# A change to a kernel

A Trainium2 kernel in raw Bass. Each change is traced through the code before it is run; then its result is given, and at the end why.

## The inputs

From the reference program:

~~~python
D_MODEL = 1024
BATCH = 1
SEQ = 512
DEPTH = 1
CTX_LEN = 256
GRID_W = 64
EPS = 1e-6
DN_HEADS = 8
DN_DK = 128
DN_DV = 128
DN_QK = DN_HEADS * DN_DK
DN_V = DN_HEADS * DN_DV
DN_CONV = 3
DN_CHUNK = 64
ATTN_HEADS = 8
ATTN_KV_HEADS = 2
ATTN_GROUP = ATTN_HEADS // ATTN_KV_HEADS
ATTN_DH = 128
ATTN_Q = ATTN_HEADS * ATTN_DH
ATTN_KV = ATTN_KV_HEADS * ATTN_DH
Q_BLOCK = 128
ROPE_THETA = 10000.0
ROPE_FREQS = ATTN_DH // 4
FFN_HIDDEN = 2816
FFN_RES_WEIGHT = 0.5
N_MOD = 9
IN_SIZES = (2 * DN_QK + DN_V, DN_V, 4 * DN_HEADS, ATTN_Q, 2 * ATTN_KV, 2 * D_MODEL)
IN_W = 2 * DN_QK + DN_V + DN_V + 4 * DN_HEADS + ATTN_Q + 2 * ATTN_KV + 2 * D_MODEL
kernel_name = 'hybrid_deltanet_gqa_macaron_prefix_block'
_drawn_inputs = setup_inputs
def setup_inputs(seed: int = 0) -> dict:
    key = jax.random.key(seed)
    ks = jax.random.split(key, 28)
    f32 = jnp.float32
    def nrm(i, shape, std):
        return std * jax.random.normal(ks[i], shape, f32)
    def gain(i, shape):
        return 1.0 + 0.1 * jax.random.normal(ks[i], shape, f32)
    dt = jnp.exp(jax.random.uniform(ks[15], (DEPTH, 2, DN_HEADS), f32, math.log(1e-3), math.log(1e-1)))
    return {
        'x': nrm(0, (BATCH, SEQ, D_MODEL), 1.0),
        'c': nrm(1, (BATCH, D_MODEL), 1.0),
        'ctx': nrm(2, (BATCH, CTX_LEN, D_MODEL), 1.0),
        'c_ctx': nrm(3, (D_MODEL,), 1.0),
        'w_mod': nrm(4, (DEPTH, D_MODEL, N_MOD * D_MODEL), 0.5 * D_MODEL ** -0.5),
        'b_mod': nrm(5, (DEPTH, N_MOD * D_MODEL), 0.01),
        'ffn1_pre': gain(6, (DEPTH, D_MODEL)),
        'ffn1_post': gain(7, (DEPTH, D_MODEL)),
        'ffn1_w_gu': nrm(8, (DEPTH, D_MODEL, 2 * FFN_HIDDEN), D_MODEL ** -0.5),
        'ffn1_w_down': nrm(9, (DEPTH, FFN_HIDDEN, D_MODEL), FFN_HIDDEN ** -0.5),
        'mix_pre': gain(10, (DEPTH, D_MODEL)),
        'mix_post': gain(11, (DEPTH, D_MODEL)),
        'w_in': nrm(12, (DEPTH, D_MODEL, IN_W), D_MODEL ** -0.5),
        'dn_conv': nrm(13, (DEPTH, DN_CONV, 2 * DN_QK + DN_V), DN_CONV ** -0.5),
        'dn_a_log': jnp.log(jax.random.uniform(ks[14], (DEPTH, 2, DN_HEADS), f32, 1.0, 16.0)),
        'dn_dt_bias': dt + jnp.log(-jnp.expm1(-dt)),
        'dn_out_norm': gain(16, (DEPTH, DN_DV)),
        'w_dn_out': nrm(17, (DEPTH, DN_V, D_MODEL), DN_V ** -0.5),
        'attn_q_norm': gain(18, (DEPTH, ATTN_DH)),
        'attn_k_norm': gain(19, (DEPTH, ATTN_DH)),
        'w_attn_out': nrm(20, (DEPTH, ATTN_Q, D_MODEL), ATTN_Q ** -0.5),
        'w_out': nrm(21, (DEPTH, D_MODEL, D_MODEL), D_MODEL ** -0.5),
        'ffn2_pre': gain(22, (DEPTH, D_MODEL)),
        'ffn2_post': gain(23, (DEPTH, D_MODEL)),
        'ffn2_w_gu': nrm(24, (DEPTH, D_MODEL, 2 * FFN_HIDDEN), D_MODEL ** -0.5),
        'ffn2_w_down': nrm(25, (DEPTH, FFN_HIDDEN, D_MODEL), FFN_HIDDEN ** -0.5),
    }
def setup_inputs(seed=0):
    import zlib
    import numpy as np
    out = dict(_drawn_inputs(seed))
    spreads = {}
    factors = {'b_mod': 3.823,
     'ffn1_post': 3.426,
     'attn_q_norm': 8.0,
     'attn_k_norm': 8.0,
     'ffn2_pre': 2.87,
     'ffn2_post': 3.91,
     'dn_out_norm': 3.493}
    for name, (base, spread) in spreads.items():
        noise = np.random.default_rng([zlib.crc32(name.encode()), seed]).standard_normal(out[name].shape)
        drawn = base * np.exp(spread * noise) if base else spread * noise
        out[name] = jnp.asarray(drawn.astype(out[name].dtype))
    for name, factor in factors.items():
        out[name] = (out[name] * factor).astype(out[name].dtype)
    return out
~~~

## The kernel

This version passes the check below. Parts that the changes do not touch are left out, as marked.

~~~python
import numpy as np
import concourse.bass as bass
from concourse import mybir
from concourse.alu_op_type import AluOpType as ALU
from contextlib import ExitStack
ACT = mybir.ActivationFunctionType
AX = mybir.AxisListType
F32 = mybir.dt.float32
F32R = mybir.dt.float32r
P = 128
D = 1024
KT = D // P
CTX, SEQ = 256, 512
T = CTX + SEQ
NC_CTX, NC_X = CTX // P, SEQ // P
NCH = NC_CTX + NC_X
EPS = 1e-6
H = 8
HKV = 2
DH = 128
HID = 2816 // P
# ... lines 22 to 26 left out
B_Q = B_KV + 5
B_DN = B_Q + H
# ... lines 29 to 35 left out
V_BMOD = 48
# ... lines 37 to 39 left out
G_CONV, G_BETA, G_GC, G_BEG, G_KD, G_DCY = 0, 9, 21, 33, 45, 57
NG = 69
class Blk:
    def __init__(self, base, it, j):
        at = base + j
        self.n = at + it * 4
        self.raw = at % RING
        self.pair = at % 2
        self.turn = at // 2 + it * 2
        self.load = at // RING + it
        self.base, self.it, self.j = base, it, j
    def ahead(self, d):
        return Blk(self.base, self.it, self.j + d)
def build(nc, W, WMOD, XT, VEC, CONV, CA, CB, OUT, XS, stop=None, dbg=None):
    ctx = ExitStack()
    with ctx:
# ... lines 56 to 63 left out
        h_hi = at("h_hi", 32, [KT, T], F32R)
        h_lo = at("h_lo", 56, [KT, T], F32R)
# ... lines 66 to 71 left out
        gall = at("gall", 85, [H, NG])
        cb = at("cb", 87.5, [14 * P + 2 * SEQ])
        w_mod = at("w_mod", 87.5, [2, KT, P])
        ident, ones, tri_ge, tri_le, swap = (ca[:, i, :] for i in range(5))
# ... lines 76 to 113 left out
        d_t = at("d_t", 138, [2, NCH, P])
        d_r = at("d_r", 144, [2, NCH, P])
# ... lines 116 to 118 left out
        d_rs = at("d_rs", 168, [SEQ + T])
        d_at = at("d_at", 174, [2, NC_X, P])
        d_qd = at("d_qd", 178, [2, NC_X, P])
# ... lines 122 to 124 left out
        d_c = at("d_c", 188, [3, T + 2])
        d_up = at("d_up", 197.125, [T + 4])
        d_z = at("d_z", 200.25, [SEQ])
# ... lines 128 to 130 left out
        hc = at("hc", 206.25, [NG])
# ... lines 132 to 141 left out
        ps = ctx.enter_context(nc.psum_tensor("ps", [P, 8, 512], F32))
        S = {}
        def s(name):
            if name not in S:
                S[name] = sem(name)
            return S[name]
        w_loaded = [s(f"w_loaded{i}") for i in range(RING)]
        wmod_loaded = [s(f"wmod_loaded{i}") for i in range(2)]
        psum_read = [s(f"psum_read{i}") for i in range(2)]
        segs_all = [(0, CTX, 0), (CTX, T, 1)]
        segs_x = [(CTX, T, 1)]
        def bank(blk, seg):
            b = 2 * blk.pair + seg
            return ps[:, b, 0:(CTX, SEQ)[seg]]
# ... lines 156 to 160 left out
        def loop(eng, iters, body, peel=False):
            if iters - peel > 0:
                with eng.Fori(0, iters - peel, 1) as it:
                    body(it)
            if peel:
                body(iters - 1)
        def all_read(eng, blocks):
            for p_ in range(2):
                eng.wait_ge(psum_read[p_], (blocks + 1 - p_) // 2 + 1)
# ... lines 170 to 184 left out
        def _(sp):
# ... lines 186 to 188 left out
            sp.dma_start(gall[:, :, 0:9], CONV).then_inc(s("conv_loaded"), 16)
# ... lines 190 to 211 left out
        def _(g):
            g.sem_inc(psum_read[0], 1)
            g.sem_inc(psum_read[1], 1)
            g.sem_inc(s("g_ready"), 1)
            g.sem_inc(s("o_at"), 1)
            g.sem_inc(s("head_done"), 1)
# ... lines 218 to 244 left out
            g.wait_ge(s("o_at"), H + 1)
            g.memset(d_up[:], 0.0).then_inc(s("d_up0"), 1)
            def bc(x):
                return x.unsqueeze(2).to_broadcast([P, x.shape[1], P])
            def head(h):
                g.wait_ge(s("d_e1"), h * 2 + 2)
                g.tensor_tensor(d_t[:, 1], d_t[:, 1], bc(hc[:, G_BETA + 6:G_BETA + 12]), ALU.mult).then_inc(s("d_eb1"), 1)
                def level(lv):
                    g.tensor_tensor(d_s[lv % 2][:, 1], d_l[:, 1], masks[:, 1, lv, :].unsqueeze(1).to_broadcast([P, NCH, P]),
                                    ALU.mult).then_inc(s("lvl1"), 1)
# ... lines 255 to 257 left out
                for d in range(2):
                    g.wait_ge(s("d_am"), h * 2 + (d + 1))
                    tri = (tri_le, tri_ge)[d]
                    g.tensor_tensor(d_at[:, d], d_at[:, d], tri.unsqueeze(1).to_broadcast([P, NC_X, P]),
                                    ALU.mult).then_inc(s("d_at"), 1)
                for lv in range(2, LEVELS):
# ... lines 264 to 267 left out
                    if lv == 2:
                        for d in range(2):
                            g.wait_ge(s("d_qe"), h * 2 + (d + 1))
                            g.tensor_tensor(d_qd[:, d], d_qd[:, d],
                                            d_c[:, 0, CTX + 2:T + 2].rearrange("p (c n) -> p c n", c=NC_X),
                                            ALU.mult).then_inc(s("d_qd"), 1)
                        g.wait_ge(s("d_tokc"), h * 2 + 2)
                    if lv in (3, 4):
                        d = lv - 3
                        g.tensor_tensor(d_kd[:, d], d_ktok[:], bc(hc[:, G_KD + 6 * d:G_KD + 6 * d + 6]),
                                        ALU.mult).then_inc(s("d_kd"), 1)
                for d in range(2):
                    g.wait_ge(s(f"lvl{d}"), h * 7 + 7)
                    g.tensor_tensor(d_l[:, d], d_vtok[:], bc(hc[:, G_BETA + 6 * d:G_BETA + 6 * d + 6]),
                                    ALU.mult).then_inc(s("d_kbvb"), 1)
                g.wait_ge(s("sv_q"), h * 28 + 24)
                g.tensor_tensor(d_s[1][:, 1], d_ktok[:], bc(hc[:, G_BEG + 6:G_BEG + 12]), ALU.mult).then_inc(s("d_kbvb"), 1)
# ... lines 285 to 288 left out
            g.wait_ge(s("gemm_done"), B_OUT + KT)
# ... lines 290 to 292 left out
        def _(a):
            zero, one, eps, eps_q = (small[:, i:i + 1] for i in range(4))
            def split(b):
                a.wait_ge(w_loaded[b.raw], (b.load + 1) * 16)
                a.activation(w_hi[:, b.pair], raw[:, b.raw], ACT.Copy).then_inc(s("w_hi"), 1)
            def step(b):
                a.wait_ge(s("gemm_done"), b.n + 1)
                if not (isinstance(b.n, int) and b.n + 2 >= NBLK):
                    split(b.ahead(2))
            def read_out(b, dst, seg_list, func=ACT.Copy):
                for lo, hi, sg_ in seg_list:
                    last = a.activation(dst(lo, hi), bank(b, sg_), func)
                last.then_inc(psum_read[b.pair], 1)
            def sumsq(r, src, lo):
# ... lines 307 to 312 left out
                for l, h_, sg_ in segs:
                    last = a.activation(n_rs[:, l:h_], ps[:, 4 + sg_, 0:h_ - l], ACT.Ln, bias=eps, scale=1.0 / D)
                last.then_inc(s("ln_ready"), 1)
                a.wait_ge(s("ln_ready"), r + 1)
                a.activation(n_rs[:, lo:T], n_rs[:, lo:T], ACT.Exp, scale=-0.5).then_inc(s("rstd"), 1)
            def pre_norm(r, p, lo):
                sumsq(r, lambda k: X[:, k, lo:T], lo)
                mi = (0, 3, 6)[p]
                for k in range(KT):
                    a.wait_ge(s("nrm_ready"), KT * p + k + 1)
                    for l, h_, sg_ in (segs_all if lo == 0 else segs_x):
                        last = a.activation(h_hi[:, k, l:h_], n_t[:, k % 2, l:h_], ACT.Identity,
                                            bias=mod[:, 8 * mi + k, sg_:sg_ + 1], scale=drv[:, 2 * p, k, sg_:sg_ + 1])
                    last.then_inc(s("h_rounded"), 1)
# ... lines 327 to 333 stand in the diff
                            step(blk)
                            if j % 2 == 0:
                                read_out(blk, lambda l, h_: sg[:, l:h_], seg_list, ACT.Silu)
                            else:
                                a.wait_ge(psum_read[blk.pair], blk.turn + 2)
                                p_ = it * 2 + j // 2
                                a.activation(g_hi[:, bass.ds(p_, 1), lo:T].rearrange("p a n -> p (a n)"), gt[:, lo:T],
                                             ACT.Copy).then_inc(s("g_rounded"), 1)
                    def down(it):
                        for j in range(4):
                            blk = Blk(b, it, j)
                            step(blk)
# ... lines 346 to 352 stand in the diff
            split(Blk(0, 0, 0))
            split(Blk(0, 0, 1))
            a.wait_ge(s("x_loaded"), 16)
            pre_norm(0, 0, 0)
            ffn(0, B_FFN1, segs_all, False)
# ... lines 358 to 363 left out
            def item_norm(n, width):
                a.activation(a_sq[:, 0:width], a_raw[:, 0:width], ACT.Square).then_inc(s("at_sq"), 1)
                a.wait_ge(s("at_ss"), n + 1)
                if width == T:
                    a.activation(a_rs[:, 0:CTX], ps[:, 4, 0:CTX], ACT.Ln, bias=eps, scale=1.0 / DH)
                    a.activation(a_rs[:, CTX:T], ps[:, 5, 0:SEQ], ACT.Ln, bias=eps, scale=1.0 / DH).then_inc(s("at_ln"), 1)
                else:
                    a.activation(a_rs[:, 0:SEQ], ps[:, 4, 0:SEQ], ACT.Ln, bias=eps, scale=1.0 / DH).then_inc(s("at_ln"), 1)
                a.wait_ge(s("at_ln"), n + 1)
                a.activation(a_rs[:, 0:width], a_rs[:, 0:width], ACT.Exp, scale=-0.5).then_inc(s("at_rs"), 1)
            for j in range(2):
# ... lines 375 to 379 left out
                a.wait_ge(psum_read[blk.pair], blk.turn + 2)
                item_norm(j, T)
            for j in range(2, 4):
# ... lines 383 to 389 left out
                a.activation(a_v[:, :, j - 2, :].rearrange("p (b c) n -> p b c n", b=2),
                             ps[:, 6:8, 0:384].rearrange("p b (c n) -> p b c n", c=3), ACT.Copy).then_inc(s("at_vc"), 1)
# ... lines 392 to 394 left out
            a.wait_ge(psum_read[blk.pair], blk.turn + 2)
            a.activation(bt[0:16, 0, :], ba[0:16, :], ACT.Exp, scale=-1.0).then_inc(s("ba_e"), 1)
            a.activation(small[32:48, 8:9], vec[32:48, V_ALOG:V_ALOG + 1], ACT.Exp).then_inc(s("ba_e"), 1)
            a.wait_ge(s("ba_abs"), 2)
            a.activation(bt[32:48, 0, :], bt[32:48, 0, :], ACT.Exp, scale=-1.0).then_inc(s("ba_e"), 1)
# ... lines 400 to 402 left out
            a.activation(bgt[:, 1, :], bgt[:, 0, :], ACT.Exp).then_inc(s("ba_x"), 1)
# ... lines 404 to 408 left out
            a.activation(bgt[:, 2, :], bgt[:, 2, :], ACT.Exp).then_inc(s("ba_x"), 1)
            a.wait_ge(s("x_spilled"), 16)
            def q_rstd(n, sl):
                a.wait_ge(s("at_ss"), n + 3)
                a.activation(q_rs[sl], ps[:, 4 + sl, 0:SEQ], ACT.Ln, bias=eps, scale=1.0 / DH).then_inc(s("at_ln"), 1)
                a.wait_ge(s("at_ln"), n + 3)
                a.activation(q_rs[sl], q_rs[sl], ACT.Exp, scale=-0.5).then_inc(s("at_rs"), 1)
            def queries(it):
                for j in range(4):
# ... lines 418 to 421 left out
                    a.activation(q_raw[j % 2], bank(blk, 1), ACT.Copy).then_inc(psum_read[blk.pair], 1)
                    a.wait_ge(psum_read[blk.pair], blk.turn + 2)
# ... lines 424 to 428 left out
            a.wait_ge(s("gall"), 1)
            a.wait_ge(s("at_rot"), H + 2)
            def heads(it):
                a.wait_ge(s("o_at"), it * 4 + 1)
                a.activation(a_vc[:], a_v[:, :, bass.ds(it, 1), :].rearrange("p c a n -> p (c a) n"),
                             ACT.Copy).then_inc(s("at_vcur"), 1)
# ... lines 435 to 445 left out
                for i in range(16):
                    t = i % 4
                    a.wait_ge(s("at_max"), it * 16 + (i + 1))
                    a.activation(a_p[:, i % 2, :].rearrange("p (b n) -> p b n", b=2),
                                 ps[:, 4 + 2 * (i % 2):6 + 2 * (i % 2), 0:384],
                                 ACT.Exp, bias=a_m[:, 1, t:t + 1], scale=DH ** -0.5,
                                 accum_out=a_m[:, 2, t:t + 1]).then_inc(s("at_p"), 1)
                    if i:
                        evac_pt(i - 1)
                    if i >= 4 and t == 2:
                        out_head(i // 4 - 1)
                evac_pt(15)
                out_head(3)
# ... lines 459 to 503 stand in the diff
                        a.wait_ge(s("sv_q"), h * 28 + 4 * lv + gr + 1)
                        a.activation(d_q[:, d, 3 * hf:3 * hf + 3].rearrange("p c n -> p (c n)"), ps[:, 4 + gr, 0:384],
                                     ACT.Copy).then_inc(s("sv_qc"), 1)
                for gr in range(4):
                    d, hf = gr // 2, gr % 2
                    a.wait_ge(s("uw"), h * 4 + gr + 1)
                    a.activation(d_q[:, d, 3 * hf:3 * hf + 3].rearrange("p c n -> p (c n)"), ps[:, 4 + gr, 0:384],
                                 ACT.Copy).then_inc(s("u_c"), 1)
                a.wait_ge(s("sc_o"), h * 8 + 8)
                a.activation(d_o[:], ps[:, 0, :], ACT.Copy).then_inc(s("od_copy"), 1)
                a.wait_ge(s("od_sum"), h + 1)
                a.activation(d_sq[:, 0:SEQ], d_o[:], ACT.Square).then_inc(s("od_sq"), 1)
                a.wait_ge(s("od_ss"), h + 1)
                a.activation(d_rs[:, 0:SEQ], ps[:, 2, :], ACT.Ln, bias=eps, scale=1.0 / DH).then_inc(s("d_ln"), 1)
# ... lines 518 to 524 stand in the diff
            for src, dst in ((o_dn, odn_hi), (o_at, oat_hi)):
                a.activation(dst[:], src[:], ACT.Copy).then_inc(s("o_rounded"), 1)
            def merge(it):
                for j in range(4):
                    blk = Blk(B_MERGE, it, j)
                    step(blk)
                    dst = (m_a[:], m_s[:, 0, :], m_b[:], m_s[:, 1, :])[j]
# ... lines 532 to 535 left out
                    read_out(blk, lambda l, h_: dst, segs_x, ACT.Sigmoid if j % 2 else ACT.Copy)
                a.wait_ge(s("merged"), it + 2)
                a.activation(m_hi[:, bass.ds(it, 1), :].rearrange("p a n -> p (a n)"), m_b[:], ACT.Copy).then_inc(s("m_rounded"), 1)
# ... lines 539 to 544 left out
            a.wait_ge(s("gemm_done"), B_OUT)
# ... lines 546 to 554 left out
        def _(v):
            def split(b):
                v.wait_ge(s("w_hi"), b.n + 1)
                v.tensor_tensor(w_lo[:, b.pair], raw[:, b.raw], w_hi[:, b.pair].bitcast(F32), ALU.subtract)\
                 .then_inc(s("w_split"), 1)
            def step(b):
                if not (isinstance(b.n, int) and b.n + 2 >= NBLK):
                    split(b.ahead(2))
            def mod_out(u, slot):
                v.wait_ge(s("mod_mm"), u + 1)
                if isinstance(u, int):
                    dst, bias = mod[:, u, :], vec[:, V_BMOD + u:V_BMOD + u + 1]
                else:
                    dst = mod[:, bass.ds(u, 1), :].rearrange("p a c -> p (a c)")
                    bias = vec[:, bass.ds(u + V_BMOD, 1)]
                v.tensor_scalar(dst, ps[:, 6 + slot, 0:2], bias, None, ALU.add).then_inc(s("mod_out"), 1)
# ... lines 571 to 585 left out
            def pre_norm(r, p, lo):
# ... lines 587 to 596 left out
                for k in range(KT):
                    v.tensor_tensor(n_t[:, k % 2, lo:T], X[:, k, lo:T], n_rs[:, lo:T], ALU.mult).then_inc(s("nrm_ready"), 1)
# ... lines 599 to 610 left out
            def post_norm(r, p, lo):
                rstd(r, lo)
                v.wait_ge(s("h_ready"), KT * (p + 1))
                for k in range(KT):
                    if k >= 2:
                        v.wait_ge(s("x_new"), KT * p + k - 1)
                    v.tensor_tensor(n_t[:, k % 2, lo:T], Y[:, k, lo:T], n_rs[:, lo:T], ALU.mult).then_inc(s("yn"), 1)
                    v.wait_ge(s("yn"), KT * p + k + 1)
                    for l, h_, sg_ in (segs_all if lo == 0 else segs_x):
                        last = v.scalar_tensor_tensor(X[:, k, l:h_], n_t[:, k % 2, l:h_], drv[:, 2 * p + 1, k, sg_:sg_ + 1],
                                                      X[:, k, l:h_], ALU.mult, ALU.add)
                    last.then_inc(s("x_new"), 1)
                v.wait_ge(s("x_new"), KT * (p + 1))
            def ffn(i, b0, seg_list, peel_last, mod_from=None):
                lo = seg_list[0][0]
                u0 = mod_from
# ... lines 627 to 633 stand in the diff
                            step(blk)
                            if j % 2:
                                v.wait_ge(s("gemm_done"), blk.n + 1)
                                v.wait_ge(psum_read[1 - blk.pair], blk.ahead(-1).turn + 2)
                                v.wait_ge(s("g_ready"), it * 2 + (pairs + hid + j // 2 + 1))
                                for l, h_, sg_ in seg_list:
                                    last = v.tensor_tensor(gt[:, l:h_], sg[:, l:h_], bank(blk, sg_), ALU.mult)
                                last.then_inc(psum_read[blk.pair], 1)
                                p_ = it * 2 + j // 2
                                v.wait_ge(s("g_rounded"), it * 2 + (pairs + hid + j // 2 + 1))
                                v.tensor_tensor(g_lo[:, bass.ds(p_, 1), lo:T].rearrange("p a n -> p (a n)"), gt[:, lo:T],
                                                g_hi[:, bass.ds(p_, 1), lo:T].rearrange("p a n -> p (a n)").bitcast(F32),
                                                ALU.subtract).then_inc(s("g_ready"), 1)
                            if u0 is not None:
                                mod_out(it * 4 + (u0 + j), j % 2)
                    def down(it, b=b, c=c, u0=u0):
                        for j in range(4):
                            blk = Blk(b, it, j)
                            step(blk)
                            if c:
                                v.wait_ge(s("gemm_done"), blk.n + 1)
                                yk = Y[:, bass.ds(it * 4 + j, 1), :].rearrange("p a n -> p (a n)")
                                for l, h_, sg_ in seg_list:
                                    last = v.tensor_tensor(yk[:, l:h_], yk[:, l:h_], bank(blk, sg_), ALU.add)
                                last.then_inc(psum_read[blk.pair], 1)
                            if u0 is not None and j % 2:
# ... lines 660 to 666 stand in the diff
            zero, one, eps, eps_q = (small[:, i:i + 1] for i in range(4))
            v.memset(zero, 0.0)
            v.memset(one, 1.0)
            v.memset(eps, EPS)
            v.memset(eps_q, EPS * DH).then_inc(s("small_set"), 1)
            v.wait_ge(s("tables_loaded"), 16)
            split(Blk(0, 0, 0))
            split(Blk(0, 0, 1))
# ... lines 675 to 679 left out
            loop(v, 7, mod_pair_out)
# ... lines 681 to 696 left out
            def item(n, width, gain, dst_x, dst_c=None, bufs=(a_raw, a_rs, a_n), bk=6):
# ... lines 698 to 708 left out
                v.tensor_tensor(a_t2[:], ps[:, bk, :], rope_s, ALU.mult).then_inc(s("at_t2"), 1)
# ... lines 710 to 719 left out
            v.wait_ge(psum_read[blk.pair], blk.turn + 2)
# ... lines 721 to 723 left out
            v.scalar_tensor_tensor(bt[32:48, 0, :], ba[32:48, :], -1.0, ba[32:48, :], ALU.mult, ALU.max).then_inc(s("ba_abs"), 1)
# ... lines 725 to 731 left out
            v.tensor_scalar(bx[32:48, :], bt[32:48, 1, :], small[32:48, 8:9], -1.0, ALU.mult, ALU.mult).then_inc(s("ba_bx"), 1)
# ... lines 733 to 758 left out
            last.then_inc(s("gall"), 1)
# ... lines 760 to 771 left out
            def heads(it):
# ... lines 773 to 779 left out
                for i in range(16):
# ... lines 781 to 785 left out
                    v.tensor_scalar(a_m[:, 1, t:t + 1], a_m[:, 0, t:t + 1], -DH ** -0.5, None, ALU.mult)\
# ... lines 787 to 789 left out
                normalise(15)
            loop(v, 2, heads)
            if stop == "at":
                return
            def bc(x):
# ... lines 795 to 807 stand in the diff
                    c = d_c[:, j, lo:]
                    tap = [hc[:, 3 * j + i:3 * j + i + 1] for i in range(3)]
                    v.tensor_scalar(c, d_up[:, lo:lo + n], tap[0], None, ALU.mult).then_inc(s("tap"), 1)
                    v.wait_ge(s("tap"), h * 6 + 2 * j + 1)
# ... lines 812 to 832 stand in the diff
                    v.tensor_tensor(d_s[lv % 2][:, 0], d_l[:, 0], masks[:, 0, lv, :].unsqueeze(1).to_broadcast([P, NCH, P]),
                                    ALU.mult).then_inc(s("lvl0"), 1)
                for d in range(2):
                    v.wait_ge(s(f"d_eb{d}"), h + 1)
                    v.wait_ge(s("d_kk"), h + 1)
                    v.tensor_tensor(d_l[:, d].rearrange("p (b c) n -> p b (c n)", b=2),
                                    d_t[:, d].rearrange("p (b c) n -> p b (c n)", b=2), ps[:, 4:6, 0:384], ALU.mult)\
                     .then_inc(s("d_l"), 1)
                v.wait_ge(s("d_l"), h * 2 + 1)
                level(0)
                for d in range(2):
# ... lines 844 to 849 stand in the diff
                level(1)
                for gr in range(4):
                    d, hf = gr // 2, gr % 2
                    v.wait_ge(s("sv_q"), h * 28 + gr + 1)
                    v.tensor_tensor(d_r[:, d, 3 * hf:3 * hf + 3], ident.unsqueeze(1).to_broadcast([P, 3, P]),
                                    ps[:, 4 + gr, 0:384].rearrange("p (c n) -> p c n", c=3), ALU.subtract)\
# ... lines 856 to 858 left out
                for lv in range(1, LEVELS):
                    for gr in range(4):
                        d, hf = gr // 2, gr % 2
                        v.wait_ge(s("sv_d"), h * 24 + 4 * (lv - 1) + gr + 1)
                        r_ = half(d_r[:, d, 3 * hf:3 * hf + 3], lv, 1 - d)
# ... lines 864 to 866 left out
                        v.tensor_tensor(r_, r_, halves(ps[:, 4 + gr, 0:192], lv), ALU.subtract).then_inc(s("sv_r"), 1)
                    if lv + 2 < LEVELS:
                        level(lv + 2)
                    elif lv == LEVELS - 2:
                        v.wait_ge(s("d_tokc"), h * 2 + 2)
                        v.tensor_tensor(d_s[1][:, 0], d_ktok[:], bc(hc[:, G_BEG:G_BEG + 6]), ALU.mult).then_inc(s("d_kb0"), 1)
# ... lines 873 to 878 left out
                for t in range(NCH):
                    for d in range(2):
                        c = ORDER[d][t]
                        if t:
                            v.wait_ge(s("sc_w"), h * 10 + 2 * (t - 1) + d + 1)
                            v.tensor_tensor(d_vn[:, d], d_q[:, d, c], ps[:, 4 + d, 0:P], ALU.subtract).then_inc(s("sc_v"), 1)
                    if t < NCH - 1:
                        for d in range(2):
                            c = ORDER[d][t]
                            v.wait_ge(s("sc_s"), h * 10 + 2 * t + d + 1)
                            if t == 0:
                                v.tensor_copy(d_st[:, d], ps[:, 6 + d, 0:P]).then_inc(s("sc_st"), 1)
# ... lines 891 to 896 stand in the diff
                v.scalar_tensor_tensor(d_o[:], d_o[:], vec[:, V_DN:V_DN + 1], d_rs[:, 0:SEQ], ALU.mult, ALU.mult)\
                 .then_inc(s("od_v"), 1)
# ... lines 899 to 905 stand in the diff
                v.wait_ge(s("o_rounded"), i + 1)
                v.tensor_tensor(lo[:], src[:], hi[:].bitcast(F32), ALU.subtract).then_inc(s("o_split"), 1)
            v.wait_ge(s("o_split"), 2)
            v.sem_inc(s("merged"), 1)
            def merge(it):
                for j in range(4):
                    blk = Blk(B_MERGE, it, j)
                    step(blk)
                    if j % 2:
                        v.wait_ge(psum_read[blk.pair], blk.turn + 2)
                        v.wait_ge(psum_read[1 - blk.pair], blk.ahead(-1).turn + 2)
                        m = (m_a, m_b)[j // 2]
                        v.tensor_tensor(m[:], m[:], m_s[:, j // 2, :], ALU.mult).then_inc(s("gated"), 1)
# ... lines 919 to 935 left out
        def _(pe):
            def mm(out, lhsT, rhs, start=True, stop=True):
                return pe.matmul(out, lhsT, rhs, start=start, stop=stop)
            def gemm(b, hi, lo, seg_list, kt=KT, off=0, ready=None):
                pe.wait_ge(s("w_split"), b.n + 1)
                pe.wait_ge(psum_read[b.pair], b.turn + 1)
                for k in range(kt):
                    if ready is not None:
                        pe.wait_ge(s("h_ready"), ready + k + 1)
                    for i, (w, x) in enumerate(((w_hi, hi), (w_hi, lo), (w_lo, hi))):
                        for l, h_, sg_ in seg_list:
                            last = mm(bank(b, sg_), w[:, b.pair, k, :], x[:, k, l - off:h_ - off],
                                      k == 0 and i == 0, k == kt - 1 and i == 2)
                last.then_inc(s("gemm_done"), 1)
# ... lines 950 to 997 left out
            for j in range(2):
# ... lines 999 to 1001 left out
                mm(ps[:, 5, 0:SEQ], ones, a_sq[:, CTX:T]).then_inc(s("at_ss"), 1)
# ... lines 1003 to 1005 left out
                mm(ps[:, 6, :], swap, a_n[:, 0:SEQ]).then_inc(s("at_swap"), 1)
            pe.wait_ge(s("at_rot"), 2)
            for j in range(2, 4):
                blk = Blk(B_KV, 0, j)
                gemm(blk, h_hi, h_lo, segs_all)
                pe.wait_ge(psum_read[blk.pair], blk.turn + 2)
# ... lines 1012 to 1025 left out
            mm(ps[:, 6, 96:192], ones, bg[:, :, 32:48]).then_inc(s("ba_sum"), 1)
            pe.wait_ge(s("ba_x"), 3)
            def queries(it):
                def q_sum(j):
                    n = it * 4 + j
                    pe.wait_ge(s("at_sq"), n + 3)
                    mm(ps[:, 4 + j % 2, :], ones, q_sq[j % 2]).then_inc(s("at_ss"), 1)
                def q_swap(j):
                    n = it * 4 + j
                    pe.wait_ge(s("at_nrm"), n + 3)
                    mm(ps[:, 6 + j % 2, :], swap, q_n[j % 2]).then_inc(s("at_swap"), 1)
# ... lines 1037 to 1046 left out
            pe.wait_ge(s("at_rot"), H + 2)
            def heads(it):
# ... lines 1049 to 1061 left out
                for i in range(16):
# ... lines 1063 to 1066 left out
                    for c in range(NCH):
                        last = pe.transpose(ps[:, c // 3, P * (c % 3):P * (c % 3) + P],
                                            a_p[:, i % 2, P * c:P * c + P], ident)
# ... lines 1070 to 1072 left out
                    if t == 3:
# ... lines 1074 to 1077 left out
                            pe.wait_ge(s("o_at"), it * 4 + j)
                        for c in range(NCH):
                            last = mm(ps[:, 2 + j % 2, :], a_vc[:, c], a_pt[j % 2][:, c], c == 0, c == NCH - 1)
                        last.then_inc(s("at_pv"), 1)
            loop(pe, 2, heads)
# ... lines 1083 to 1118 stand in the diff
                    d, hf = gr // 2, gr % 2
                    pe.wait_ge(s(f"lvl{d}"), h * 7 + 1)
# ... lines 1121 to 1127 stand in the diff
                        pe.wait_ge(s(f"lvl{d}"), h * 7 + lv + 1)
                        pe.wait_ge(s("sv_r"), h * 28 + 4 * (lv - 1) + gr + 1)
                        for i in range(3):
                            last = mm(ps[:, 4 + gr, P * i:P * i + P], d_s[lv % 2][:, d, 3 * hf + i], d_r[:, d, 3 * hf + i])
                        last.then_inc(s("sv_q"), 1)
                    for gr in range(4):
                        d, hf = gr // 2, gr % 2
                        pe.wait_ge(s("sv_qc"), h * 24 + 4 * (lv - 1) + gr + 1)
                        q3, t3 = (half(x[:, d, 3 * hf:3 * hf + 3], lv, o) for x, o in ((d_q, 1 - d), (d_t, d)))
                        for i in range(3):
                            last = mm(ps[:, 4 + gr, 64 * i:64 * i + 64], d_t[:, d, 3 * hf + i], q3[:, i])
# ... lines 1139 to 1155 left out
                pe.wait_ge(s("d_qd"), h * 2 + 2)
                pe.wait_ge(s("d_at"), h * 2 + 2)
                for t in range(NCH):
                    if t:
                        for d in range(2):
                            pe.wait_ge(s("sc_st"), h * 10 + 2 * (t - 1) + d + 1)
                            mm(ps[:, 4 + d, 0:P], d_t[:, d, ORDER[d][t]], d_st[:, d]).then_inc(s("sc_w"), 1)
                    for d in range(2):
                        c = ORDER[d][t]
                        vn = d_q[:, d, c]
                        if t:
                            vn = d_vn[:, d]
                            if c >= NC_CTX:
                                mm(ps[:, d, P * (c - NC_CTX):P * (c - NC_CTX) + P], d_st[:, d], d_qd[:, d, c - NC_CTX], True, False)
                            pe.wait_ge(s("sc_v"), h * 10 + 2 * (t - 1) + d + 1)
                        if t < NCH - 1:
                            mm(ps[:, 6 + d, 0:P], d_kd[:, d, c], vn).then_inc(s("sc_s"), 1)
# ... lines 1173 to 1181 stand in the diff
            def merge(it):
                for j in range(4):
                    hi, lo, off = ((odn_hi, odn_lo, CTX), (h_hi, h_lo, 0), (oat_hi, oat_lo, CTX), (h_hi, h_lo, 0))[j]
                    gemm(Blk(B_MERGE, it, j), hi, lo, segs_x, off=off)
            loop(pe, KT, merge)
            pe.wait_ge(s("m_ready"), KT)
            def out_proj(it):
                for j in range(4):
                    gemm(Blk(B_OUT, it, j), m_hi, m_lo, segs_x, off=CTX)
            loop(pe, KT // 4, out_proj)
# ... lines 1192 to 1226 left out
def _ffn_blocks(w_gu, w_down):
    gu = _tiles(w_gu)
    out, hid = [], 0
    for n in FCH:
        pair = np.stack([gu[hid:hid + n], gu[HID + hid:HID + hid + n]], 1)
# ... lines 1232 to 1234 left out
def layout(i):
# ... lines 1236 to 1255 left out
    conv = i["dn_conv"][0].reshape(3, 3, H, P).transpose(3, 2, 1, 0).reshape(P, H, 9)
# ... lines 1257 to 1270 left out
~~~

## The check

Each version is built for the chip and then run in the instruction-level simulator with its race detector on. The run must end, and the outputs must be finite and agree with the reference within bounds. A version can fail by a data race, a semaphore race, a deadlock, NaN or inf, wrong values, a read of memory that it has not written, or a refusal by the build. The simulator fills memory that was never written with NaN and refuses most reads of bytes that still belong to an earlier tile.

## Change 1, to the kernel above

~~~diff
--- before.py
+++ after.py
@@ -327,7 +327,7 @@
             def ffn(i, b0, seg_list, peel_last):
                 lo = seg_list[0][0]
                 for kind, b, n, c, hid in ffn_parts(b0):
-                    last_part = peel_last and kind == "down" and c == 2
+                    lastpart = peel_last and kind == "down" and c == 2
                     def up(it):
                         for j in range(4):
                             blk = Blk(b, it, j)
@@ -346,7 +346,7 @@
                             if c == 0:
                                 read_out(blk, lambda l, h_: Y[:, bass.ds(it * 4 + j, 1), l:h_].rearrange("p a n -> p (a n)"),
                                          seg_list)
-                    loop(a, n // 4, up if kind == "up" else down, last_part)
+                    loop(a, n // 4, up if kind == "up" else down, lastpart)
             a.wait_ge(s("small_set"), 1)
             a.wait_ge(s("tables_loaded"), 16)
             a.activation(silc[:], vec[:, V_C:V_C + 2 * KT].rearrange("p (k c) -> p k c", c=2), ACT.Silu).then_inc(s("silc"), 1)
@@ -459,45 +459,51 @@
             loop(a, 2, heads)
             if stop == "at":
                 return
-            def dn_head(h):
+            def take(b):
+                a.wait_ge(s("gemm_done"), b.n + 1)
+                if b.j:
+                    a.wait_ge(s("conv"), b.it * 3 + b.j)
+                    a.activation(d_up[:, 1:CTX + 1], bank(b, 0), ACT.Copy)
+                a.activation(d_up[:, CTX + 3:T + 3], bank(b, 1), ACT.Copy).then_inc(psum_read[b.pair], 1)
+                split(b.ahead(2))
+            def dn_head(h, final):
                 b = [Blk(B_DN, h, j) for j in range(4)]
-                step(b[0])
-                a.wait_ge(s("head_done"), h + 1)
-                a.activation(d_up[:, CTX + 3:T + 3], bank(b[0], 1), ACT.Copy).then_inc(psum_read[b[0].pair], 1)
-                for j in (1, 2):
-                    step(b[j])
-                    a.wait_ge(s("conv"), h * 3 + j)
-                    a.activation(d_up[:, 1:CTX + 1], bank(b[j], 0), ACT.Copy)
-                    a.activation(d_up[:, CTX + 3:T + 3], bank(b[j], 1), ACT.Copy).then_inc(psum_read[b[j].pair], 1)
-                step(b[3])
-                a.activation(d_z[:], bank(b[3], 1), ACT.Silu).then_inc(psum_read[b[3].pair], 1)
-                a.activation(d_c[:, 0, CTX + 2:], d_c[:, 0, CTX + 2:], ACT.Silu)
-                a.activation(d_c[:, 1, 0:CTX], d_c[:, 1, 0:CTX], ACT.Silu)
-                a.activation(d_c[:, 1, CTX + 2:], d_c[:, 1, CTX + 2:], ACT.Silu).then_inc(s("d_silu"), 1)
-                a.wait_ge(s("conv"), h * 3 + 3)
-                a.activation(d_c[:, 2, :], d_c[:, 2, :], ACT.Silu).then_inc(s("d_silu"), 1)
-                a.wait_ge(s("d_silu"), h * 2 + 1)
+                take(b[0])
+                for d in range(2):
+                    a.wait_ge(s("d_mn"), h * 4 + 2 * d + 1)
+                    a.activation(d_t[:, d], d_t[:, d], ACT.Exp).then_inc(s("d_e1"), 1)
+                    a.wait_ge(s("d_mn"), h * 4 + 2 * d + 2)
+                    a.activation(d_r[:, d, 0:NC_X], d_r[:, d, 0:NC_X], ACT.Exp, scale=-1.0).then_inc(s("d_e2"), 1)
+                    a.activation(d_qd[:, d, 0], ps[:, 4 + 2 * d, 2 * P:3 * P], ACT.Exp)
+                    a.activation(d_qd[:, d, 1:NC_X].rearrange("p c n -> p (c n)"), ps[:, 5 + 2 * d, 0:384], ACT.Exp)\
+                     .then_inc(s("d_qe"), 1)
+                take(b[1])
+                a.activation(d_c[:, 0, CTX + 2:], d_c[:, 0, CTX + 2:], ACT.Silu).then_inc(s("d_silu"), 1)
+                a.wait_ge(s("d_silu"), h * 3 + 1)
                 a.activation(d_sq[:, 0:SEQ], d_c[:, 0, CTX + 2:], ACT.Square)
+                a.wait_ge(s("conv"), h * 3 + 2)
+                a.activation(d_c[:, 1, :], d_c[:, 1, :], ACT.Silu).then_inc(s("d_silu"), 1)
+                a.wait_ge(s("d_silu"), h * 3 + 2)
                 a.activation(d_sq[:, SEQ:SEQ + CTX], d_c[:, 1, 0:CTX], ACT.Square)
                 a.activation(d_sq[:, SEQ + CTX:], d_c[:, 1, CTX + 2:], ACT.Square).then_inc(s("d_sq"), 1)
+                take(b[2])
                 a.wait_ge(s("d_ss"), h + 1)
                 a.activation(d_rs[:, 0:SEQ], ps[:, 4, :], ACT.Ln, bias=eps_q, scale=float(DH))
                 a.activation(d_rs[:, SEQ:SEQ + CTX], ps[:, 5, 0:CTX], ACT.Ln, bias=eps)
                 a.activation(d_rs[:, SEQ + CTX:], ps[:, 6, :], ACT.Ln, bias=eps).then_inc(s("d_ln"), 1)
                 a.wait_ge(s("d_ln"), h * 2 + 1)
                 a.activation(d_rs[:], d_rs[:], ACT.Exp, scale=-0.5).then_inc(s("d_rstd"), 1)
+                a.wait_ge(s("conv"), h * 3 + 3)
+                a.activation(d_c[:, 2, :], d_c[:, 2, :], ACT.Silu).then_inc(s("d_silu"), 1)
+                a.wait_ge(s("gemm_done"), b[3].n + 1)
+                a.wait_ge(s("head_done"), h + 1)
+                a.activation(d_z[:], bank(b[3], 1), ACT.Silu).then_inc(psum_read[b[3].pair], 1)
                 for i, dst in enumerate((d_ktok, d_vtok)):
                     a.wait_ge(s("d_tok"), h * 2 + (i + 1))
-                    a.activation(dst[:].rearrange("p (b c) n -> p b (c n)", b=2), ps[:, 2 * i:2 * i + 2, 0:384], ACT.Copy)\
+                    a.activation(dst[:].rearrange("p (b c) n -> p b (c n)", b=2), ps[:, 2 - 2 * i:4 - 2 * i, 0:384], ACT.Copy)\
                      .then_inc(s("d_tokc"), 1)
-                for d in range(2):
-                    a.wait_ge(s("d_mn"), h * 4 + 2 * d + 1)
-                    a.activation(d_t[:, d], d_t[:, d], ACT.Exp).then_inc(s("d_e1"), 1)
-                    a.wait_ge(s("d_mn"), h * 4 + 2 * d + 2)
-                    a.activation(d_r[:, d, 0:NC_X], d_r[:, d, 0:NC_X], ACT.Exp, scale=-1.0).then_inc(s("d_e2"), 1)
-                    a.activation(d_qd[:, d, 0], ps[:, 2 * d, 2 * P:3 * P], ACT.Exp)
-                    a.activation(d_qd[:, d, 1:NC_X].rearrange("p c n -> p (c n)"), ps[:, 2 * d + 1, 0:384], ACT.Exp)\
-                     .then_inc(s("d_qe"), 1)
+                    if i == 0:
+                        split(b[3].ahead(2))
                 for lv in range(1, LEVELS):
                     for gr in range(4):
                         d, hf = gr // 2, gr % 2
@@ -518,7 +524,9 @@
                 a.wait_ge(s("d_ln"), h * 2 + 2)
                 a.activation(d_rs[:, 0:SEQ], d_rs[:, 0:SEQ], ACT.Exp, scale=-0.5).then_inc(s("od_rstd"), 1)
             a.wait_ge(s("d_up0"), 1)
-            loop(a, H, dn_head)
+            with a.Fori(0, H - 1, 1) as h:
+                dn_head(h, False)
+            dn_head(H - 1, True)
             if stop == "dn":
                 return
             a.wait_ge(s("head_done"), H + 1)
@@ -627,7 +635,7 @@
                 pairs = i * HID
                 ys = 2 * KT * i
                 for kind, b, n, c, hid in ffn_parts(b0):
-                    last_part = peel_last and kind == "down" and c == 2
+                    lastpart = peel_last and kind == "down" and c == 2
                     def up(it, b=b, hid=hid, u0=u0):
                         for j in range(4):
                             blk = Blk(b, it, j)
@@ -660,7 +668,7 @@
                                 mod_out(it * 2 + (u0 + j // 2), j // 2)
                     if kind == "down" and c:
                         all_read(v, b - 2 * FCH[c])
-                    loop(v, n // 4, up if kind == "up" else down, last_part)
+                    loop(v, n // 4, up if kind == "up" else down, lastpart)
                     if u0 is not None:
                         u0 += n if kind == "up" else n // 2
                 all_read(v, b0 + N_FFN)
@@ -795,13 +803,11 @@
                 return x.unsqueeze(2).to_broadcast([P, x.shape[1], P])
             v.wait_ge(s("gall"), 1)
             v.wait_ge(s("d_up0"), 1)
-            def dn_head(h):
+            def tables(h):
+                v.tensor_copy(hc[:], gall[:, bass.ds(h, 1), :].rearrange("p a n -> p (a n)")).then_inc(s("hc"), 1)
+            def dn_head(h, final):
                 b = [Blk(B_DN, h, j) for j in range(4)]
-                v.wait_ge(s("head_done"), h + 1)
-                v.tensor_copy(hc[:], gall[:, bass.ds(h, 1), :].rearrange("p a n -> p (a n)")).then_inc(s("hc"), 1)
-                v.wait_ge(s("hc"), h + 1)
-                for j in range(3):
-                    step(b[j])
+                def conv(j):
                     v.wait_ge(psum_read[b[j].pair], b[j].turn + 2)
                     lo = CTX + 2 if j == 0 else 0
                     n = T + 2 - lo
@@ -812,21 +818,25 @@
                     v.scalar_tensor_tensor(c, d_up[:, lo + 1:lo + 1 + n], tap[1], c, ALU.mult, ALU.add).then_inc(s("tap"), 1)
                     v.wait_ge(s("tap"), h * 6 + 2 * j + 2)
                     v.scalar_tensor_tensor(c, d_up[:, lo + 2:lo + 2 + n], tap[2], c, ALU.mult, ALU.add).then_inc(s("conv"), 1)
-                step(b[3])
-                v.wait_ge(s("d_rstd"), h + 1)
-                v.tensor_tensor(d_c[:, 0, CTX + 2:], d_c[:, 0, CTX + 2:], d_rs[:, 0:SEQ], ALU.mult)
-                v.tensor_tensor(d_c[:, 1, 0:CTX], d_c[:, 1, 0:CTX], d_rs[:, SEQ:SEQ + CTX], ALU.mult)
-                v.tensor_tensor(d_c[:, 1, CTX + 2:], d_c[:, 1, CTX + 2:], d_rs[:, SEQ + CTX:], ALU.mult).then_inc(s("d_qk"), 1)
+                    step(b[j])
+                v.wait_ge(s("hc"), h + 1)
+                conv(0)
                 for d in range(2):
                     v.wait_ge(s("d_row"), h * 2 + (d + 1))
                     v.tensor_tensor(d_q[:, d].rearrange("p (b c) n -> p b c n", b=2),
                                     hc[:, G_GC + 6 * d:G_GC + 6 * d + 6].rearrange("p (b c) -> p b c", b=2)
                                     .unsqueeze(3).to_broadcast([P, 2, 3, P]),
-                                    ps[:, 2 * d:2 * d + 2, 0:384].rearrange("p b (c n) -> p b c n", c=3), ALU.subtract)\
+                                    ps[:, 4 + 2 * d:6 + 2 * d, 0:384].rearrange("p b (c n) -> p b c n", c=3), ALU.subtract)\
                      .then_inc(s("d_diff"), 1)
                     v.wait_ge(s("d_diff"), h * 2 + (d + 1))
                     v.tensor_scalar(d_t[:, d], d_q[:, d], 0.0, None, ALU.min).then_inc(s("d_mn"), 1)
                     v.tensor_scalar(d_r[:, d, 0:NC_X], d_q[:, d, NC_CTX:], 0.0, None, ALU.max).then_inc(s("d_mn"), 1)
+                conv(1)
+                conv(2)
+                v.wait_ge(s("d_rstd"), h + 1)
+                v.tensor_tensor(d_c[:, 1, 0:CTX], d_c[:, 1, 0:CTX], d_rs[:, SEQ:SEQ + CTX], ALU.mult)
+                v.tensor_tensor(d_c[:, 1, CTX + 2:], d_c[:, 1, CTX + 2:], d_rs[:, SEQ + CTX:], ALU.mult).then_inc(s("d_qk"), 1)
+                v.tensor_tensor(d_c[:, 0, CTX + 2:], d_c[:, 0, CTX + 2:], d_rs[:, 0:SEQ], ALU.mult).then_inc(s("d_qk"), 1)
                 v.wait_ge(s("d_e1"), h * 2 + 1)
                 v.tensor_tensor(d_t[:, 0], d_t[:, 0], bc(hc[:, G_BETA:G_BETA + 6]), ALU.mult).then_inc(s("d_eb0"), 1)
                 def level(lv):
@@ -844,6 +854,7 @@
                     v.wait_ge(s("d_e2"), h * 2 + (d + 1))
                     v.tensor_tensor(d_at[:, d].rearrange("p c n -> p (c n)"), d_r[:, d, 0:NC_X].rearrange("p c n -> p (c n)"),
                                     ps[:, 6, :], ALU.mult).then_inc(s("d_am"), 1)
+                step(b[3])
                 for d in range(2):
                     v.wait_ge(s(f"lvl{d}"), h * 7 + 1)
                     v.tensor_tensor(d_t[:, d], ident.unsqueeze(1).to_broadcast([P, NCH, P]), d_s[0][:, d], ALU.subtract)
@@ -891,6 +902,9 @@
                             else:
                                 v.scalar_tensor_tensor(d_st[:, d], d_st[:, d], hc[:, G_DCY + 6 * d + c:G_DCY + 6 * d + c + 1],
                                                        ps[:, 6 + d, 0:P], ALU.mult, ALU.add).then_inc(s("sc_st"), 1)
+                if not final:
+                    v.wait_ge(s("sc_st"), h * 10 + 10)
+                    tables(h + 1)
                 v.wait_ge(s("od_copy"), h + 1)
                 v.tensor_tensor(d_o[:], d_o[:], ps[:, 1, :], ALU.add).then_inc(s("od_sum"), 1)
                 v.wait_ge(s("od_rstd"), h + 1)
@@ -899,7 +913,10 @@
                 v.wait_ge(s("od_v"), h + 1)
                 v.tensor_tensor(o_dn[:, bass.ds(h, 1), :].rearrange("p a n -> p (a n)"), d_o[:], d_z[:], ALU.mult)\
                  .then_inc(s("head_done"), 1)
-            loop(v, H, dn_head)
+            tables(0)
+            with v.Fori(0, H - 1, 1) as h:
+                dn_head(h, False)
+            dn_head(H - 1, True)
             if stop == "dn":
                 return
             for i, (src, hi, lo) in enumerate(((o_dn, odn_hi, odn_lo), (o_at, oat_hi, oat_lo))):
@@ -1083,36 +1100,44 @@
             if stop == "at":
                 return
             pe.wait_ge(s("o_at"), H + 1)
-            def dn_head(h):
-                pe.wait_ge(s("head_done"), h + 1)
-                for j in range(4):
-                    gemm(Blk(B_DN, h, j), h_hi, h_lo, segs_x if j in (0, 3) else segs_all)
+            def dn_gemm(h, j):
+                gemm(Blk(B_DN, h, j), h_hi, h_lo, segs_x if j in (0, 3, 4) else segs_all)
+            def dn_head(h, final):
+                b = [Blk(B_DN, h, j) for j in range(4)]
+                pe.wait_ge(s("hc"), h + 1)
+                for d in range(2):
+                    for c in range(NCH):
+                        g_ = hc[:, G_GC + 6 * d + c:G_GC + 6 * d + c + 1]
+                        last = mm(ps[:, 4 + 2 * d + c // 3, P * (c % 3):P * (c % 3) + P], g_.to_broadcast([P, P]), ident)
+                    last.then_inc(s("d_row"), 1)
+                dn_gemm(h, 1)
+                dn_gemm(h, 2)
                 pe.wait_ge(s("d_sq"), h + 1)
+                pe.wait_ge(s("d_qe"), h * 2 + 2)
                 mm(ps[:, 4, :], ones, d_sq[:, 0:SEQ])
                 mm(ps[:, 5, 0:CTX], ones, d_sq[:, SEQ:SEQ + CTX])
                 mm(ps[:, 6, :], ones, d_sq[:, SEQ + CTX:]).then_inc(s("d_ss"), 1)
-                pe.wait_ge(s("d_qk"), h + 1)
+                dn_gemm(h, 3)
                 off = [c * P + (2 if c >= NC_CTX else 0) for c in range(NCH)]
-                for i in range(2):
-                    if i == 1:
-                        pe.wait_ge(s("d_silu"), h * 2 + 2)
+                def tokens(i):
                     for c in range(NCH):
-                        last = pe.transpose(ps[:, 2 * i + c // 3, P * (c % 3):P * (c % 3) + P],
-                                            d_c[:, 1 + i, off[c]:off[c] + P], ident)
+                        last = pe.transpose(ps[:, 2 - 2 * i + c // 3, P * (c % 3):P * (c % 3) + P],
+                                             d_c[:, 1 + i, off[c]:off[c] + P], ident)
                     last.then_inc(s("d_tok"), 1)
+                pe.wait_ge(s("d_qk"), h * 2 + 1)
                 for c in range(NCH):
                     kc = d_c[:, 1, off[c]:off[c] + P]
                     mm(ps[:, 4 + c // 3, P * (c % 3):P * (c % 3) + P], kc, kc)
+                pe.wait_ge(s("d_qk"), h * 2 + 2)
                 for c in range(NC_X):
                     last = mm(ps[:, 6, P * c:P * c + P], d_c[:, 1, off[c + NC_CTX]:off[c + NC_CTX] + P],
-                              d_c[:, 0, off[c + NC_CTX]:off[c + NC_CTX] + P])
+                               d_c[:, 0, off[c + NC_CTX]:off[c + NC_CTX] + P])
                 last.then_inc(s("d_kk"), 1)
-                for d in range(2):
-                    pe.wait_ge(s("d_tokc"), h * 2 + (d + 1))
-                    for c in range(NCH):
-                        g_ = hc[:, G_GC + 6 * d + c:G_GC + 6 * d + c + 1]
-                        last = mm(ps[:, 2 * d + c // 3, P * (c % 3):P * (c % 3) + P], g_.to_broadcast([P, P]), ident)
-                    last.then_inc(s("d_row"), 1)
+                pe.wait_ge(psum_read[b[2].pair], b[2].turn + 2)
+                tokens(0)
+                pe.wait_ge(psum_read[b[3].pair], b[3].turn + 2)
+                pe.wait_ge(s("d_silu"), h * 3 + 3)
+                tokens(1)
                 pe.wait_ge(s("d_l"), h * 2 + 2)
                 pe.wait_ge(s("d_am"), h * 2 + 2)
                 for gr in range(4):
@@ -1121,7 +1146,7 @@
                     for i in range(3):
                         last = pe.transpose(ps[:, 4 + gr, P * i:P * i + P], d_s[0][:, d, 3 * hf + i], ident)
                     last.then_inc(s("sv_q"), 1)
-                pe.wait_ge(s("d_qe"), h * 2 + 2)
+                pe.wait_ge(s("d_tokc"), h * 2 + 2)
                 for lv in range(1, LEVELS):
                     for gr in range(4):
                         d, hf = gr // 2, gr % 2
@@ -1173,9 +1198,14 @@
                         if c >= NC_CTX:
                             mm(ps[:, d, P * (c - NC_CTX):P * (c - NC_CTX) + P], vn, d_at[:, d, c - NC_CTX], False, True)\
                                 .then_inc(s("sc_o"), 1)
+                if not final:
+                    dn_gemm(h, 4)
                 pe.wait_ge(s("od_sq"), h + 1)
                 mm(ps[:, 2, :], ones, d_sq[:, 0:SEQ]).then_inc(s("od_ss"), 1)
-            loop(pe, H, dn_head)
+            dn_gemm(0, 0)
+            with pe.Fori(0, H - 1, 1) as h:
+                dn_head(h, False)
+            dn_head(H - 1, True)
             if stop == "dn":
                 return
             pe.wait_ge(s("o_split"), 2)
~~~

### Trace

1. Hunks in order.
 - Scalar ffn: `last_part` becomes `lastpart`.
 - Scalar `dn_head`: adds `take(b)`. The exps of d_t, d_r, d_qd move to the front, and those of d_qd read banks 4..7. `d_silu` rises from 2 to 3 per head, the d_z read moves back, and the token copies swap banks.
 - Scalar and Vector `Fori` over H-1 heads plus a final int head. Vector rename as above.
 - Vector: `tables` fills hc one head ahead. `conv(j)` ends with `step(b[j])`, the differences read banks 4..7, `d_qk` is 2 per head, and `step(b[3])` comes later.
 - Tensor: rows go first into banks 4..7, gemm 0 of the next head is issued at the end of the scan, tokens go to banks 2,3 then 0,1, and the `d_qe` wait becomes a `d_tokc` wait.

2. Names. In both printed ffn bodies the definition and the single use are renamed together. `final` is passed everywhere. `take` calls `split` without the NBLK test, but merge and output blocks follow the DN blocks, so the targets exist.

3. Block parity. ffn is 44 up blocks plus 3 x 8 down blocks, 68. If B_KV is 68 (its line is left out), B_DN = 68+5+8 = 81. So b0 has pair 1 (bank 3), b1 pair 0 (banks 0,1), b2 pair 1 (banks 2,3), b3 pair 0 (bank 1), and j=4 pair 1 (bank 3). Tokens(0) into 2,3 waits for b[2] and tokens(1) into 0,1 waits for b[3], which fits. For b2 at h=0, turn is 41 and the count after its read is 1 + 41 + 1 = 43 = turn+2.

4. Is hc overwritten while in use? `tables(h + 1)` follows `v.wait_ge(s("sc_st"), h * 10 + 10)`. sc_st gets 2 increments for t=0..4, so 10 per head, and the wait covers the last decay read. Tensor's row reads precede d_row, which Vector waited for. GpSimd's G_KD and G_BEG products feed the scan; the waits on d_kd and d_kbvb in Tensor fall in left-out lines, but the scan's inputs are those products, and Vector's sc_s waits come after them. Values: tables(0), then tables(1..7) from h=0..6, none in the last head; the wait `hc >= h+1` meets each one.

5. Rows into banks 4..7 at head h+1. Their last readers are Vector's d_vn (4,5) and d_st (6,7). Tensor waited sc_v up to h*10+10, and hc comes after the sc_st wait. Both are closed. At h=0, o_at H+1 is waited before any DN work.
 Within the head, Vector reads 4,5 for d=0 while Tensor fills 6,7, which are different banks. Scalar reads 4+2d only after d_mn at h*4+2d+2, past Vector's read of the same banks. The skill's PSUM page counts reads against reads as collisions too, and these are ordered.

6. Sums of squares write banks 4,5,6 after `d_qe` h*2+2. Scalar's exp for d=1 is behind all four d_mn increments, so both readers are finished. Products k·k overwrite 4,5 after d_qk h*2+1, which follows d_rstd and hence the Ln reads. Bank 6 waits for the second d_qk.

7. Does q reach GpSimd too early, now that d_qe fires before q exists? `d_qd` multiplies d_c[:,0] at lv 2. GpSimd has by then waited d_am h*2+d+1 in its d_at loop; d_am follows d_kk, and d_kk follows d_qk h*2+2. q is normalised. The other old chain, d_ktok for d_kd, still has `d_tokc` h*2+2.

8. d_up. take(b0) no longer waits head_done. Its previous reader is conv(2) of the last head, and Scalar waited `conv` h*3+3 there before the silu of row 2. take(b1), take(b2) wait conv h*3+1, +2. At h=0 d_up0 is waited. conv(1) covers columns 0 to T+2, so the silu over all of d_c[:,1,:] reads written bytes.
 d_silu: q is 1, k is 2, v is 3; the waits h*3+1, +2, +3 match.

9. Early gemm j=4 into bank 3. The old contents were copied under w_c, which Tensor waits before the scan. psum_read pair 1 needs the b2 read, already given. Weights: Scalar splits b4 in take(b2) after gemm_done of b2, Vector in conv(2)'s step. od_ss uses bank 2, a different bank from 3. Next head's gemm 2 writes bank 2 only after take(b0), which is later on Scalar than the Ln of bank 2 and its d_ln wait. Gemm 1 writes banks 0,1; Tensor waited od_sq, behind od_copy and od_sum.

10. Deadlock, head 0. Tensor: gemm 0, hc, rows, gemm 1 (block 82 split during queries), gemm 2 needs take(b0) and conv(0)'s step, both free to run. Scalar waits d_mn, Vector has d_row. take(b1) needs conv 1; conv(1) needs take(b1). Squares need conv 2, and take(b2) follows. conv(2) then reads it. Tensor meets d_sq, issues sums, gemm 3 with block b3 split by take(b1) and conv(1)'s step. d_z needs head_done 1, the initial value. tokens(0) needs take(b2) and d_qk; Scalar copies, then splits b5; Vector's step(b[3]) waits for that split after d_am and nothing on that path needs it. No cycle.
 Middle head h=3: d_z waits head_done 4, given at the end of head 2; Vector has already left that head. Tensor's next-gemm needs w_split of b4, done. Last head h=7: no j=4; splits of b4, b5 are merge blocks 0 and 1, as the merge expects.

11. Other write-after-read cases. d_q, d_t, d_r are rewritten after d_row of the new head, and Tensor matmuls complete in program order, so the scan reads are past. d_qd is rewritten by Scalar after gemm_done of the early gemm, issued after the scan. d_rs of the next head follows conv increments that Vector issues after waiting od_v. d_sq is rewritten after Scalar waited od_ss. d_z follows head_done; d_o is rewritten much later, past it as well.

12. Aliases. d_qd, d_t and d_r are now live while d_sq and d_rs are written. d_rs occupies 168 to 173, below d_at at 174, and d_t and d_r end at 150. d_sq's address line is left out and stays unguessed. For d_q an overlap would be harmless, since Scalar writes d_sq after every d_mn.

13. Weighing. No printed line gives a fault. The riskiest new access is the early gemm and the hc refill beside the running tail of a head; `v.wait_ge(s("sc_st"), h * 10 + 10)` and the w_c wait close it. The remaining risk is the unseen placement of d_sq and the unseen load order. The forecast is a pass.

Verdict before the run: it passes the check (chance of passing: 86 in 100).

### Result

The version passed the check.

## Why change 1 passed

A near version deadlocked:

~~~text
DeadlockException: Deadlock detected!
simulate(): machine quiescent with 6 timeline(s) still parked — deadlock:
  Core 0: ACT waits for PE, PE waits for ACT.
  The program has branches, so an instruction said to be still to come may never run.
  Core 0: ACT is stuck at I-1253 (EventSemaphore, just before kernel.py:500): gemm_done (Sem140) is 88 and must be >= 89. PE I-7061 (Matmult, kernel.py:955) adds 1 on each pass of its loop, and PE is stuck in that loop at I-9554; 37 more instructions would add to it.
[cut]
~~~

From that version to this one (the hunks that bear on the fault; 10 others are left out):

~~~diff
--- before.py
+++ after.py
@@ -1103,5 +1103,5 @@
             def dn_gemm(h, j):
                 gemm(Blk(B_DN, h, j), h_hi, h_lo, segs_x if j in (0, 3, 4) else segs_all)
-            def dn_head(h, last):
+            def dn_head(h, final):
                 b = [Blk(B_DN, h, j) for j in range(4)]
                 pe.wait_ge(s("hc"), h + 1)
@@ -1199,5 +1199,5 @@
                             mm(ps[:, d, P * (c - NC_CTX):P * (c - NC_CTX) + P], vn, d_at[:, d, c - NC_CTX], False, True)\
                                 .then_inc(s("sc_o"), 1)
-                if not last:
+                if not final:
                     dn_gemm(h, 4)
                 pe.wait_ge(s("od_sq"), h + 1)
~~~

The place most easily broken is `dn_gemm(h, 4)`, the only source of gemm 0 for heads 1 to 7. `if not final:` keeps it, because nothing printed assigns `final`.

The near version named that parameter `last`. Tensor's solve then runs `last = mm(ps[:, 4 + gr, P * i:P * i + P], ...)`, so `last` holds an instruction when `if not last:` is reached. The guard is false and the gemm is never built.

The message fits, with B_DN = 81. Head 0 leaves `gemm_done` at 85. In head 1, gemms 1, 2 and 3 raise it to 86, 87 and 88, satisfying the waits of `take(b[0])`, `take(b[1])` and `take(b[2])`, each with the gemm of the block after its own. ACT then parks at `a.wait_ge(s("gemm_done"), b[3].n + 1)`, that is 88 + 1 = 89, before the d_z activation. PE likely waits at `pe.wait_ge(psum_read[b[3].pair], b[3].turn + 2)`, which that activation would raise; the message does not name PE's wait.

The deciding rule is Python name binding, from the code: a local assignment replaces the parameter. The gemm is absent from the near version's built program, so the same waits would starve on a chip (not run).

The trace in hindsight. Steps 9 and 10 carried the verdict: the early gemm's bank, weights and wait order were followed and hold. The gap is step 2, which says `final` is passed everywhere but never asks whether a later assignment rebinds the flag; step 9 takes the guarded gemm as issued. Step 3's B_DN = 81 rested on a left-out line; 88 and 89 in the message agree with it. Step 4 rested on unseen waits for d_kd and d_kbvb, and step 12 on the unseen address of d_sq. The pass settles those only for the simulator's run.

To carry over. When a builder function gains a flag parameter that guards emitted instructions, check every assignment between its entry and the guard for the same name, then count the semaphore that the guarded instructions feed.
